# A change to a kernel

A Trainium2 kernel in Tile. Each change is traced through the code before it is run; then its result is given, and at the end why.

## The inputs

From the reference program:

~~~python
D_MODEL = 1024
BATCH = 1
SEQ = 512
DEPTH = 2
N_MIXERS = 3
N_SSD_LAYERS = (DEPTH + 2) // N_MIXERS
N_S5_LAYERS = (DEPTH + 1) // N_MIXERS
N_DSA_LAYERS = DEPTH // N_MIXERS
NORM_EPS = 1e-6
FFN_DIM = 2816
SSD_INNER = 2 * D_MODEL
SSD_HEAD_DIM = 64
SSD_HEADS = SSD_INNER // SSD_HEAD_DIM
SSD_GROUPS = 8
SSD_HEADS_PER_GROUP = SSD_HEADS // SSD_GROUPS
SSD_STATE = 128
SSD_CONV = 4
SSD_CONV_DIM = SSD_INNER + 2 * SSD_GROUPS * SSD_STATE
SSD_PROJ = SSD_INNER + SSD_CONV_DIM + SSD_HEADS
SCAN_CHUNK_MAX = 256
S5_GROUP_WIDTH = 16
S5_GROUPS = D_MODEL // S5_GROUP_WIDTH
S5_STATE = 64
ATTN_HEADS = 16
ATTN_HEAD_DIM = D_MODEL // ATTN_HEADS
IDX_HEADS = 8
IDX_DIM = 64
TOPK_MAX = 256
QUERY_BLOCK = 128
ROPE_THETA = 10000.0
DSA_Q = ATTN_HEADS * ATTN_HEAD_DIM
DSA_PROJ = DSA_SPLITS[-1] + IDX_HEADS
kernel_name = "hybrid_ssd_s5_dsa_macaron"
~~~

The reference program's inputs, by name, type and shape:

~~~text
x: float32 [1, 512, 1024]
ffn1_norm: float32 [2, 1024]
ffn1_w_in: float32 [2, 1024, 5632]
ffn1_w_out: float32 [2, 2816, 1024]
mix_norm: float32 [2, 1024]
ffn2_norm: float32 [2, 1024]
ffn2_w_in: float32 [2, 1024, 5632]
ffn2_w_out: float32 [2, 2816, 1024]
ssd_in_proj: float32 [1, 1024, 6176]
ssd_conv_w: float32 [1, 4, 4096]
ssd_conv_b: float32 [1, 4096]
ssd_dt_bias: float32 [1, 32]
ssd_a_log: float32 [1, 32]
ssd_d: float32 [1, 32]
ssd_gate_norm: float32 [1, 2048]
ssd_out_proj: float32 [1, 2048, 1024]
s5_b_re: float32 [1, 64, 64, 16]
s5_b_im: float32 [1, 64, 64, 16]
s5_c_re: float32 [1, 64, 16, 64]
s5_c_im: float32 [1, 64, 16, 64]
s5_lam_re: float32 [1, 64, 64]
s5_lam_im: float32 [1, 64, 64]
s5_log_step: float32 [1, 64]
s5_d: float32 [1, 1024]
s5_glu_w: float32 [1, 1024, 2048]
s5_glu_b: float32 [1, 2048]
dsa_in_proj: float32 [0, 1024, 1736]
dsa_out_proj: float32 [0, 1024, 1024]
final_norm: float32 [1024]
~~~

## The kernel

This version passes the check below. Parts that the changes do not touch are left out, as marked.

~~~python
import math
from contextlib import ExitStack
import concourse.bass as bass
import concourse.tile as tile
from concourse import mybir
from concourse.masks import make_identity
from concourse._compat import with_exitstack
F32 = mybir.dt.float32
F32R = mybir.dt.float32r
I32 = mybir.dt.int32
AF = mybir.ActivationFunctionType
OP = mybir.AluOpType
AX = mybir.AxisListType
T = 512
D = 1024
KD = 8
FF = 2816
FT = 22
PARTS = ((0, 8), (8, 15), (15, 22))
NG = 8
EPS = 1e-6
MAGIC = 12582912.0
MAN = {mybir.EngineType.PE}
STAGES = ["f1_0", "ssd", "f2_0", "f1_1", "s5", "f2_1"]
@with_exitstack
def trunk_kernel(ctx, tc, x, ffn1_norm, ffn1_w_in, ffn1_w_out, mix_norm, ffn2_norm, ffn2_w_in, ffn2_w_out,
                 ssd_in_proj, ssd_conv_w, ssd_conv_b, ssd_dt_bias, ssd_a_log, ssd_d, ssd_gate_norm, ssd_out_proj,
                 s5_b_re, s5_b_im, s5_c_re, s5_c_im, s5_lam_re, s5_lam_im, s5_log_step, s5_d, s5_glu_w, s5_glu_b,
                 final_norm, out):
    nc = tc.nc
    V, S, G, PE = nc.vector, nc.scalar, nc.gpsimd, nc.tensor
    const = ctx.enter_context(tc.tile_pool(name="const", bufs=1))
    wpool = ctx.enter_context(tc.tile_pool(name="wpool", bufs=3))
    hpool = ctx.enter_context(tc.tile_pool(name="hpool", bufs=8))
    work = ctx.enter_context(tc.tile_pool(name="work", bufs=2))
    psum = ctx.enter_context(tc.tile_pool(name="psum", bufs=4, space=bass.MemoryType.PSUM))
    dram = ctx.enter_context(tc.tile_pool(name="dram", bufs=1, space=bass.MemoryType.DRAM))
    def mm_ps():
        return psum.tile([128, 512], F32, tag="mm", name="mm", bufs=4)
    def aux_ps():
        return psum.tile([128, 512], F32, tag="aux", name="aux", bufs=4)
    def rows_ap(src, r0, n, w=128):
        return bass.AP(tensor=src.tensor, offset=src.offset + r0 * w, ap=[[w, n], [1, w]])
    ident = const.tile([128, 128], F32, name="ident")
    G.memset(ident, 0.0)
    make_identity(nc, ident)
    identr = const.tile([128, 128], F32R, name="identr")
    V.tensor_copy(identr, ident)
    ones = const.tile([128, 128], F32, name="ones")
    V.memset(ones, 1.0)
    kmask = const.tile([128, 16], F32, name="kmask")
    V.tensor_reduce(kmask, ident.rearrange("p (k q) -> p k q", q=8), axis=AX.X, op=OP.add)
    qres = const.tile([128, 8], F32, name="qres")
    V.tensor_reduce(qres, ident.rearrange("p (k q) -> p q k", q=8), axis=AX.X, op=OP.add)
    qsel = const.tile([128, 128], F32, name="qsel")
    V.tensor_copy(qsel.rearrange("p (c q) -> p c q", q=8), qres[:, None, :].to_broadcast([128, 16, 8]))
    xT = [const.tile([128, T], F32, name=f"xT{d}") for d in range(KD)]
    xin_es = ExitStack()
    xin = xin_es.enter_context(tc.tile_pool(name="xin", bufs=1))
    xt4 = xin.tile([128, 4, D], F32, name="xt4")
    for j in range(4):
        js = slice(j * 256, j * 256 + 256)
        nc.sync.dma_start(xt4[:, :, js], x[0].rearrange("(t p) d -> p t d", p=128)[:, :, js])
    vrow = [xin.tile([n, 128], F32, name=f"vrow{i}") for i, n in enumerate((104, 128, 18, 16))]
    cols = [const.tile([128, v.shape[0]], F32, name=f"cols{i}") for i, v in enumerate(vrow)]
    C = {"f1": (3, 0), "cw": (1, 0), "sd": (2, 0), "dtb": (2, 16), "al": (2, 17)}
    def cols_of(i):
        n = vrow[i].shape[0]
        p = aux_ps()
        PE.transpose(p[:, :n], vrow[i], ident[0:n, 0:n])
        V.tensor_copy(cols[i], p[:, :n])
    nc.scalar.dma_start(vrow[3], rows_ap(ffn1_norm, 0, 16))
    cols_of(3)
    r = 0
    for nm, src, n in (("mix", mix_norm, 16), ("f2", ffn2_norm, 16), ("fin", final_norm, 8),
                       ("gn", ssd_gate_norm, 16), ("cb", ssd_conv_b, 32), ("gb", s5_glu_b, 16)):
        G.dma_start(vrow[0][r:r + n], rows_ap(src, 0, n))
        C[nm] = (0, r)
        r += n
    G.dma_start(vrow[1], rows_ap(ssd_conv_w, 0, 128))
    sdr = xin.tile([16, 2], F32, name="sdr")
    G.dma_start(sdr, rows_ap(ssd_d, 0, 16, 2))
    V.tensor_copy(vrow[2][0:16].rearrange("a (h p) -> a h p", p=64), sdr[:, :, None].to_broadcast([16, 2, 64]))
    for i, src in enumerate((ssd_dt_bias, ssd_a_log)):
        G.dma_start(vrow[2][16 + i:17 + i].rearrange("a (q h) -> a q h", q=4),
                    bass.AP(tensor=src.tensor, offset=src.offset, ap=[[32, 1], [0, 4], [1, 32]]))
    def col(nm, j=0, n=1):
        i, r0 = C[nm]
        return cols[i][:, r0 + j:r0 + j + n]
    def newton_rsqrt(ps4, n, scale):
        v = work.tile([128, 16], F32, name="nw_v")[:, :n]
        hv = work.tile([128, 16], F32, name="nw_h")[:, :n]
        y = work.tile([128, 16], F32, name="nw_y")[:, :n]
        a = work.tile([128, 16], F32, name="nw_a")[:, :n]
        V.tensor_scalar(v, ps4, scale, EPS, op0=OP.mult, op1=OP.add)
        V.tensor_scalar(hv, v, -0.5, None, op0=OP.mult)
        V.tensor_scalar(a.bitcast(I32), v.bitcast(I32), 1, None, op0=OP.logical_shift_right)
        V.tensor_scalar(y.bitcast(I32), a.bitcast(I32), -1, 0x5f3759df, op0=OP.mult, op1=OP.add)
        for _ in range(3):
            V.tensor_tensor(a, y, y, op=OP.mult)
            V.tensor_tensor(a, a, hv, op=OP.mult)
            V.scalar_tensor_tensor(y, a, 1.5, y, op0=OP.add, op1=OP.mult)
        return y
    def compact_sum(accs, p=None, first=True, last=True):
        p = p or aux_ps()
        for i, acc in enumerate(accs):
            for c in range(4):
                for q in range(4):
                    PE.matmul(p[q * 32:(q + 1) * 32, c:c + 1], acc[:, c * 128 + q * 32:c * 128 + q * 32 + 32],
                              ones[:, 0:1], start=first and i == 0 and c == 0, stop=last and i == len(accs) - 1,
                              skip_group_check=True)
        return p
    def bcast_rows(y4):
        p = aux_ps()
        for c in range(4):
            PE.transpose(p[:, c * 128:(c + 1) * 128], y4[:, c:c + 1].to_broadcast([128, 128]), ident)
        return p
    class Prep:
        def __init__(self, kind, gain, sink=None):
            self.kind, self.gain, self.sink = kind, gain, sink
            self.H, self.L = [None] * KD, [None] * KD
            self.acc = None
        def square(self, d):
            sq = work.tile([128, T], F32, name="sq")
            S.activation(sq, xT[d], AF.Square)
            if d == 0:
                self.acc = work.tile([128, T], F32, name="acc", bufs=1)
                V.tensor_copy(self.acc, sq)
            elif d < KD - 1:
                V.tensor_tensor(self.acc, self.acc, sq, op=OP.add)
            else:
                self.ps = compact_sum([self.acc, sq])
        def take(self, d):
            g = col(self.gain[0], self.gain[1] + d)
            if self.kind == "hilo":
                h = hpool.tile([128, T], F32R, name="hH")
                S.activation(h, xT[d], AF.Copy, scale=g)
                lo = hpool.tile([128, T], F32R, name="hL")
                V.scalar_tensor_tensor(lo, xT[d], g, h.bitcast(F32), op0=OP.mult, op1=OP.subtract)
                self.H[d], self.L[d] = h, lo
                self.square(d)
            else:
                self.square(d)
                self.sink(d, g)
        def finish(self):
            self.y4 = newton_rsqrt(self.ps[:, 0:4], 4, 1.0 / D)
            if self.kind == "hilo":
                self.rbc = work.tile([128, T], F32, name="rbc")
                S.copy(self.rbc, bcast_rows(self.y4))
    def load_w(src, kt, eng=None):
        st = wpool.tile([128, KD, 128], F32, name="wst", bufs=4)[:, :kt]
        (eng or nc.sync).dma_start(st, src.rearrange("(k p) c -> p k c", p=128))
        return split_w(st, kt)
    def split_w(st, kt):
        hi = wpool.tile([128, KD, 128], F32R, name="whi", bufs=3)[:, :kt]
        S.copy(hi, st)
        lo = wpool.tile([128, KD, 128], F32R, name="wlo", bufs=3)[:, :kt]
        V.tensor_tensor(lo, st, hi.bitcast(F32), op=OP.subtract)
        return hi, lo
    def proj(ps, w, H, L, first=True, last=True):
        hi, lo = w
        n = len(H)
        for k in range(n):
            PE.matmul(ps, hi[:, k], H[k], start=first and k == 0, stop=False)
            PE.matmul(ps, hi[:, k], L[k], start=False, stop=False)
            PE.matmul(ps, lo[:, k], H[k], start=False, stop=last and k == n - 1)
    def ffn(pr, w_in, w_out, nxt, fill=()):
        fill = list(fill)
        def pop():
            if fill:
                fill.pop(0)()
        with tc.tile_pool(name="ffn", bufs=2) as fp:
            for a, b in PARTS:
                AH, AL = [], []
                for f in range(a, b):
# ... lines 176 to 180 left out
                    gt = fp.tile([128, T], F32, name="gt")
                    V.tensor_tensor(gt, pg, pr.rbc, op=OP.mult)
                    S.activation(gt, gt, AF.Silu)
                    up = fp.tile([128, T], F32, name="up")
                    V.tensor_tensor(up, pu, pr.rbc, op=OP.mult)
                    V.tensor_tensor(up, up, gt, op=OP.mult)
                    ah = fp.tile([128, T], F32R, name="ah", bufs=8)
                    S.copy(ah, up)
                    al = fp.tile([128, T], F32R, name="al", bufs=8)
                    V.tensor_tensor(al, up, ah.bitcast(F32), op=OP.subtract)
# ... lines 191 to 193 left out
                for d in range(KD):
# ... lines 195 to 199 left out
                    pop()
            while fill:
                fill.pop(0)()
        nxt.finish()
    def ssd(pr, nxt):
        w_in, w_out = ssd_in_proj[0], ssd_out_proj[0]
        with ExitStack() as es:
            sc = es.enter_context(tc.tile_pool(name="ssdc", bufs=1))
            sp = es.enter_context(tc.tile_pool(name="ssd", bufs=2))
            wd = wpool.tile([128, KD, 128], F32, name="wst", bufs=4)
# ... lines 210 to 214 left out
            v = sp.tile([128, T], F32, name="y")
            V.tensor_tensor(v, pd, pr.rbc, op=OP.mult)
            V.tensor_scalar(v, v, col("dtb"), None, op0=OP.add)
            ax = sp.tile([128, T], F32, name="m")
            V.scalar_tensor_tensor(ax, v, -1.0, v, op0=OP.mult, op1=OP.max)
            ex = sp.tile([128, T], F32, name="m")
            S.activation(ex, ax, AF.Exp, scale=-1.0)
            w1 = sp.tile([128, T], F32, name="cv")
            V.tensor_scalar(w1, ex, 1.0, None, op0=OP.add)
            ln = sp.tile([128, T], F32, name="y")
            S.activation(ln, w1, AF.Ln)
            rw = sp.tile([128, T], F32, name="m")
# ... lines 227 to 229 left out
            dt = sp.tile([128, T], F32, name="m")
            V.scalar_tensor_tensor(dt, v, 0.0, ln, op0=OP.max, op1=OP.add)
            V.tensor_tensor(dt, dt, w1, op=OP.subtract)
            acol = sc.tile([128, 1], F32, name="acol")
            S.activation(acol, col("al"), AF.Exp)
            V.tensor_scalar(acol, acol, -1.0, None, op0=OP.mult)
            dA = sp.tile([128, T], F32, name="y")
            V.tensor_scalar(dA, dt, acol, None, op0=OP.mult)
            rst = sp.tile([128, 4, 128], F32, tag="cb", name="rst", bufs=1)
            V.memset(rst, 1.0)
            V.memset(rst[:, :, 0:1], 0.0)
            cs = sp.tile([128, T], F32, name="y")
            V.tensor_tensor_scan(cs, rst.rearrange("p a b -> p (a b)"), dA, 0.0, op0=OP.mult, op1=OP.add)
            cse = sc.tile([128, 4], F32, name="cse")
            V.tensor_copy(cse, cs[:, 127::128])
            ew = sp.tile([128, T], F32, name="cv")
            for c in range(4):
                S.activation(ew[:, c * 128:(c + 1) * 128], cs[:, c * 128:(c + 1) * 128], AF.Exp, scale=-1.0,
                             bias=cse[:, c:c + 1])
            dce = sc.tile([128, 4], F32, name="dce")
            S.activation(dce, cse, AF.Exp)
            pack = sp.tile([128, T], F32, name="m")
            V.tensor_copy(pack[0:32], dt[0:32])
            V.tensor_scalar(pack[32:64], cs[32:64], -1.0, None, op0=OP.mult)
            V.tensor_tensor(pack[64:128], dt[64:128], ew[64:128], op=OP.mult)
            tok = sc.tile([128, 4, 128], F32, name="tok")
            cshl = sc.tile([128, T], F32R, name="cshl")
            S.copy(cshl, cs)
            V.tensor_tensor(cshl[32:64], cs[32:64], cshl[32:64].bitcast(F32), op=OP.subtract)
            sel = sc.tile([128, 32], F32R, name="sel")
            V.memset(sel.bitcast(F32), 0.0)
            V.tensor_copy(sel[0:32], ident[0:32, 0:32])
            V.tensor_copy(sel[32:64], ident[32:64, 32:64])
            mneg = sc.tile([128, 128], F32R, name="mneg")
            mf = sp.tile([128, 128], F32, name="mf", bufs=1)
            G.memset(mf, 0.0)
            G.affine_select(out=mf, in_=mf, compare_op=OP.is_ge, fill=-1e30, base=0, pattern=[[1, 128]],
                            channel_multiplier=-1)
            V.tensor_copy(mneg, mf)
            dd = sp.tile([32, 4, 32], F32, name="dd", bufs=1)
            V.tensor_tensor(dd, ident[0:32, None, 0:32].to_broadcast([32, 4, 32]),
                            dce[0:32, :, None].to_broadcast([32, 4, 32]), op=OP.mult)
            decS = sc.tile([128, 4, 32], F32, name="decS")
            def dt_tok():
                ptk = aux_ps()
                for c in range(4):
                    PE.transpose(ptk[:, c * 128:(c + 1) * 128], pack[:, c * 128:(c + 1) * 128], ident)
                V.tensor_copy(tok.rearrange("p a b -> p (a b)"), ptk)
                pds = aux_ps()
                PE.matmul(pds[:, :128], ones[0:32], dd.rearrange("p a b -> p (a b)"), start=True, stop=True)
                V.tensor_copy(decS.rearrange("p a b -> p (a b)"), pds[:, :128])
            def conv(ct):
                c0 = 2048 + ct * 128
                p = mm_ps()
                proj(p, load_w(w_in[:, c0:c0 + 128], KD), pr.H, pr.L)
                raw = sp.tile([128, T + 4], F32, name="raw")
                G.memset(raw[:, 0:4], 0.0)
                V.tensor_tensor(raw[:, 4:], p, pr.rbc, op=OP.mult)
                cv = sp.tile([128, T], F32, name="cv")
                S.activation(cv, raw[:, 1:T + 1], AF.Copy, scale=col("cw", ct))
                for j in range(1, 4):
                    V.scalar_tensor_tensor(cv, raw[:, 1 + j:T + 1 + j], col("cw", j * 32 + ct), cv, op0=OP.mult,
                                           op1=OP.add)
                return cv
            def silu(cv, ct, nm):
                o = sp.tile([128, T], F32, name=nm)
                S.activation(o, cv, AF.Silu, bias=col("cb", ct))
                return o
            YH, YL = [None] * 16, [None] * 16
            pend = []
            def pop():
                if pend:
                    pend.pop(0)()
            def out_rows(a, b, last=False):
                for d in range(KD):
                    po = mm_ps()
                    proj(po, load_w(w_out[a * 128:b * 128, d * 128:(d + 1) * 128], b - a), YH[a:b], YL[a:b])
                    V.tensor_tensor(xT[d], po, xT[d], op=OP.add)
                    if last:
                        nxt.take(d)
                    pop()
            def gate(ct, nm):
                p = mm_ps()
                proj(p, load_w(w_in[:, ct * 128:(ct + 1) * 128], KD), pr.H, pr.L)
                z = sp.tile([128, T], F32, name="cv")
                V.tensor_tensor(z, p, pr.rbc, op=OP.mult)
                sz = sp.tile([128, T], F32, name=nm)
                S.activation(sz, z, AF.Silu)
                return sz
            def scan(g, BT, CT, XS, SZ):
                st = {}
                def head():
                    pcb = aux_ps()
                    for c in range(4):
                        s = slice(c * 128, (c + 1) * 128)
                        PE.matmul(pcb[:, s], BT[:, s], CT[:, s], start=True, stop=True)
                    st["cb"] = sp.tile([128, T], F32, name="cb", bufs=1)
                    S.copy(st["cb"], pcb)
                    dtx = sp.tile([128, 4, 256], F32, name="dtx", bufs=1)
                    wx = sp.tile([128, 3, 256], F32, name="wx", bufs=1)
                    for c2 in range(2):
                        px = aux_ps()
                        for c in range(2):
                            for e in range(2):
                                PE.transpose(px[:, c * 256 + e * 128:c * 256 + e * 128 + 128],
                                             XS[e][:, (2 * c2 + c) * 128:(2 * c2 + c + 1) * 128], ident)
                        pv = px.rearrange("p (c h k) -> p c h k", c=2, h=4)
                        for dst, o in ((wx, 64), (dtx, 0)):
                            n = min(2, dst.shape[1] - 2 * c2)
                            V.tensor_tensor(dst[:, 2 * c2:2 * c2 + n].rearrange("p c (h k) -> p c h k", h=4), pv[:, :n],
                                            tok[:, 2 * c2:2 * c2 + n, o + 4 * g:o + 4 * g + 4][:, :, :, None]
                                            .to_broadcast([128, n, 4, 64]), op=OP.mult)
                    pbt = aux_ps()
                    for c in range(3):
                        s = slice(c * 128, (c + 1) * 128)
                        PE.transpose(pbt[:, s], BT[:, s], ident)
                    btok = sp.tile([128, 384], F32, name="btok", bufs=1)
                    S.copy(btok, pbt[:, :384])
                    st["dtx"], st["wx"], st["bt"] = dtx, wx, btok
                def states():
                    SS = [None] * 4
                    pst = [aux_ps() for _ in range(2)]
                    pst = [pst[0][:, 0:256], pst[0][:, 256:512], pst[1][:, 0:256]]
                    for c in range(3):
                        PE.matmul(pst[c], st["bt"][:, c * 128:(c + 1) * 128], st["wx"][:, c], start=True, stop=True)
                    for c in range(3):
                        sn = sp.tile([128, 256], F32, name=f"st{c + 1}", bufs=1)
                        if c == 0:
                            V.tensor_copy(sn, pst[c])
                        else:
                            V.tensor_tensor(sn.rearrange("p (h k) -> p h k", h=4),
                                            SS[c].rearrange("p (h k) -> p h k", h=4),
                                            decS[:, c, 4 * g:4 * g + 4][:, :, None].to_broadcast([128, 4, 64]),
                                            op=OP.mult)
                            V.tensor_tensor(sn, sn, pst[c], op=OP.add)
                        SS[c + 1] = sn
                    st["SS"] = SS
                def decay(e):
                    M = []
                    for hh in range(2):
                        h = 4 * g + 2 * e + hh
                        pE = aux_ps()
                        PE.matmul(pE, sel[:, h:h + 1].to_broadcast([128, 128]), cshl, start=True, stop=False)
                        PE.matmul(pE, identr, mneg[:, None, :].to_broadcast([128, 4, 128]), start=False, stop=True)
                        m = sp.tile([128, T], F32, name="m")
                        for c in range(4):
                            s = slice(c * 128, (c + 1) * 128)
                            S.activation(m[:, s], pE[:, s], AF.Exp, bias=tok[:, c, 32 + h:33 + h])
                        V.tensor_tensor(m, m, st["cb"], op=OP.mult)
                        M.append(m)
                    st["M", e] = M
                def outp(e):
                    M = st["M", e]
                    selp = sp.tile([128, 2, 64], F32R, name="selp")
                    h0 = 4 * g + 2 * e
                    V.tensor_copy(selp, sel[:, h0:h0 + 2].bitcast(F32)[:, :, None].to_broadcast([128, 2, 64]))
                    pe_ = mm_ps()
                    PE.matmul(pe_, selp.rearrange("p a b -> p (a b)"), cshl, start=True, stop=True)
                    ecs = sp.tile([128, T], F32, name="ecs")
                    S.activation(ecs[:, 128:], pe_[:, 128:], AF.Exp)
                    po = aux_ps()
                    for c in range(1, 4):
                        s = slice(c * 128, (c + 1) * 128)
                        PE.matmul(po[:, s], st["SS"][c][:, e * 128:(e + 1) * 128], CT[:, s], start=True, stop=True)
                    V.tensor_tensor(ecs[:, 128:], ecs[:, 128:], po[:, 128:], op=OP.mult)
                    py = aux_ps()
                    for c in range(4):
                        for hh in range(2):
                            s = slice(c * 128, (c + 1) * 128)
                            k0 = (2 * e + hh) * 64
                            PE.matmul(py[hh * 64:(hh + 1) * 64, s], st["dtx"][:, c, k0:k0 + 64], M[hh][:, s], start=True,
                                      stop=True)
                    y = sp.tile([128, T], F32, name="y")
                    V.scalar_tensor_tensor(y, XS[e], col("sd", 2 * g + e), py, op0=OP.mult, op1=OP.add)
                    V.tensor_tensor(y[:, 128:], y[:, 128:], ecs[:, 128:], op=OP.add)
                    V.tensor_tensor(y, y, SZ[e], op=OP.mult)
                    sq = work.tile([128, T], F32, name="sq")
                    S.activation(sq, y, AF.Square)
                    st["y", e], st["sq", e] = y, sq
                def norm():
                    st["r"] = newton_rsqrt(compact_sum([st["sq", 0], st["sq", 1]])[:, 0:4], 4, 1.0 / 256)
                def final():
                    pb = bcast_rows(st["r"])
                    for e in range(2):
                        yn = st["y", e]
                        V.scalar_tensor_tensor(yn, yn, col("gn", 2 * g + e), pb, op0=OP.mult, op1=OP.mult)
                        yh = sp.tile([128, T], F32R, name="yh", bufs=8)
                        S.copy(yh, yn)
                        yl = sp.tile([128, T], F32R, name="yl", bufs=8)
                        V.tensor_tensor(yl, yn, yh.bitcast(F32), op=OP.subtract)
                        YH[2 * g + e], YL[2 * g + e] = yh, yl
                def both(*fs):
                    return lambda: [f() for f in fs]
                return both(head, *fin), [both(states, lambda: decay(0)), both(lambda: outp(0), lambda: decay(1)),
                                          lambda: outp(1), lambda: None, norm], final
            pend += [lambda: None] * 4 + [dt_tok]
            fin = []
            for g in range(NG):
                BT = silu(conv(16 + g), 16 + g, "BT")
                pop()
                CT = silu(conv(24 + g), 24 + g, "CT")
                pop()
                XS, SZ = [], []
                for e in range(2):
                    XS.append(silu(conv(2 * g + e), 2 * g + e, f"xs{e}"))
                    pop()
                for e in range(2):
                    SZ.append(gate(2 * g + e, f"sz{e}"))
                    if e == 0:
                        pop()
                while pend:
# ... lines 441 to 451 left out
            while pend:
                pop()
            out_rows(12, 16, last=True)
        nxt.finish()
    s5 = {}
    def s5_setup(pp, part):
        if part == 0:
            s5["H"] = dram.tile([128, 64, 128], F32, name="d_H")
            s5["P"] = dram.tile([128, 64, 256], F32, name="d_P")
            s5["t"] = [dram.tile([128, 2, 8, 64], F32, name=f"d_t{i}") for i in range(8)]
        d_H, d_P, d_t = s5["H"], s5["P"], s5["t"]
        st = {}
        def sm(nm, n=64):
            return pp.tile([128, n], F32, name="p_" + nm, bufs=1)
        def tt(o, a, b, op):
            V.tensor_tensor(o, a, b, op=op)
        def expf(o, src):
            a, n, r_, t = sm("ea"), sm("en"), sm("er"), sm("et")
            V.tensor_scalar(a, src, -87.0, 88.0, op0=OP.max, op1=OP.min)
            V.tensor_scalar(n, a, 1.4426950408889634, MAGIC, op0=OP.mult, op1=OP.add)
            V.tensor_scalar(n, n, -MAGIC, None, op0=OP.add)
# ... lines 473 to 484 left out
        def load():
            st["step"] = sm("step")
            G.dma_start(st["step"], bass.AP(tensor=s5_log_step.tensor, offset=s5_log_step.offset, ap=[[0, 128], [1, 64]]))
            lrow = pp.tile([64, 2, 2, 64], F32, name="p_lrow", bufs=1)
# ... lines 489 to 492 left out
            for i in range(2):
                PE.transpose(p[:, i * 64:(i + 1) * 64], lrow[:, i].rearrange("g a b -> g (a b)"), ident[0:64, 0:64])
            st["lr"], st["li"] = sm("lr"), sm("li")
            V.tensor_copy(st["lr"], p[:, 0:64])
            V.tensor_copy(st["li"], p[:, 64:128])
            sg = pp.tile([128, 2], F32, name="p_sg", bufs=1)
# ... lines 499 to 502 left out
        def load_bc(i):
            gs = slice(i * 8, i * 8 + 8)
            for nm, top, bot in (("B1", s5_b_re, s5_b_im), ("B2", s5_b_im, s5_b_re)):
                st[nm, i] = pp.tile([128, 8, 16], F32, name="p_" + nm, bufs=2)
# ... lines 507 to 509 left out
            crow = pp.tile([128, 3, 64], F32, name="p_crow", bufs=2)
# ... lines 511 to 513 left out
            for j in range(2):
                PE.transpose(p[:, j * 128:(j + 1) * 128], crow[:, j:j + 2].rearrange("g a b -> g (a b)"), ident)
            st["C", i] = pp.tile([128, 2, 8, 16], F32, name="p_C", bufs=2)
            S.copy(st["C", i].rearrange("p a g c -> p (a g c)"), p[:, 0:256])
        def load_d():
            drow = pp.tile([64, 16], F32, name="p_drow", bufs=1)
            G.dma_start(drow, s5_d[0].rearrange("(g c) -> g c", c=16))
            p = aux_ps()
            PE.transpose(p[0:16, 0:64], drow, ident[0:64, 0:64])
            dT = pp.tile([16, 64], F32, name="p_dT", bufs=1)
            V.tensor_copy(dT, p[0:16, 0:64])
            st["dT"] = dT
            zz = pp.tile([16, 112], F32, name="p_zz", bufs=1)
            G.memset(zz, 0.0)
            ov = d_P.rearrange("(c q) g m -> q c g m", q=8)
            for q in range(1, 8):
                G.dma_start(ov[q, :, :, 128:128 + 16 * q], zz[:, None, 0:16 * q].to_broadcast([16, 64, 16 * q]))
        def lam():
            lr, li, step = st["lr"], st["li"], st["step"]
# ... lines 533 to 539 left out
            for cst in (6.28125, 0.0019340515136718750, 1.2556659e-6):
                V.scalar_tensor_tensor(th, n, -cst, th, op0=OP.mult, op1=OP.add)
            V.tensor_scalar(th, th, 3.1415925, -3.1415925, op0=OP.min, op1=OP.max)
            S.activation(s, th, AF.Sin)
            S.activation(sh, th, AF.Sin, scale=0.5)
# ... lines 545 to 559 left out
            PR = pp.tile([128, 9, 64], F32, name="p_PR", bufs=1)
            PI = pp.tile([128, 9, 64], F32, name="p_PI", bufs=1)
# ... lines 562 to 565 left out
            tA = pp.tile([128, 8, 64], F32, name="p_tA", bufs=1)
            def cmul(oR, oI, aR, aI, bR, bI, t_):
                tt(oR, aR, bR, OP.mult)
                tt(t_, aI, bI, OP.mult)
                tt(oR, oR, t_, OP.subtract)
                tt(oI, aR, bI, OP.mult)
                tt(t_, aI, bR, OP.mult)
                tt(oI, oI, t_, OP.add)
            yield
            for w in (1, 2, 4):
                bR = PR[:, w:w + 1].to_broadcast([128, w, 64])
                bI = PI[:, w:w + 1].to_broadcast([128, w, 64])
                cmul(PR[:, w + 1:2 * w + 1], PI[:, w + 1:2 * w + 1], PR[:, 1:w + 1], PI[:, 1:w + 1], bR, bI, tA[:, :w])
            yield
# ... lines 580 to 595 left out
            ER = pp.tile([128, 8, 64], F32, tag="p_w", name="p_ER", bufs=5)
            EI = pp.tile([128, 8, 64], F32, tag="p_w", name="p_EI", bufs=5)
            cmul(ER, EI, PR[:, 0:8], PI[:, 0:8], c0r[:, None, :].to_broadcast([128, 8, 64]),
                 c0i[:, None, :].to_broadcast([128, 8, 64]), tA)
            for nm, e in (("ER", ER), ("EI", EI)):
                st[nm] = pp.tile([128, 64, 8], F32, name="p_r" + nm, bufs=1)
# ... lines 602 to 606 left out
            s5["rho"] = const.tile([128, 64], F32, name="rho")
            V.tensor_copy(s5["rho"], ea)
            V.tensor_scalar(s, s, st["sg"][:, 0:1], None, op0=OP.mult)
            def usq(cc, ss):
                tt(t, cc, ss, OP.mult)
                tt(cc, cc, cc, OP.mult)
                tt(d1, ss, ss, OP.mult)
                tt(den, cc, d1, OP.add)
                tt(cc, cc, d1, OP.subtract)
                V.tensor_scalar(den, den, -1.0, 2.0, op0=OP.mult, op1=OP.add)
                tt(cc, cc, den, OP.mult)
                V.scalar_tensor_tensor(ss, t, 2.0, den, op0=OP.mult, op1=OP.mult)
            for _ in range(3):
                usq(c, s)
            UC = pp.tile([128, 6, 64], F32, name="p_UC", bufs=1)
            US = pp.tile([128, 2, 6, 64], F32, name="p_US", bufs=1)
# ... lines 623 to 633 left out
        def tables(i):
            gs = slice(i * 8, i * 8 + 8)
            cs = pp.tile([128, 2, 8, 64], F32, name="p_cs", bufs=2)
            tb = pp.tile([128, 2, 8, 32], F32, name="p_tb", bufs=1)
            V.memset(cs[:, 0, :, 0:1], 1.0)
            V.memset(cs[:, 1, :, 0:1], 0.0)
            for j in range(6):
                w = 1 << j
                shp = [128, 2, 8, w]
                bR = st["UC"][:, j, gs][:, None, :, None].to_broadcast(shp)
                bI = st["US"][:, :, j, gs][:, :, :, None].to_broadcast(shp)
                a_ = cs[:, :, :, 0:w]
                sw = bass.AP(tensor=cs.tensor, offset=cs.offset + 512, ap=[list(cs.ap[0]), [-512, 2], [64, 8], [1, w]])
# ... lines 647 to 651 left out
        def ops(i):
            gs = slice(i * 4, i * 4 + 4)
            Ht = pp.tile([128, 4, 16, 8], F32, tag="p_w", name="p_Ht", bufs=5)
            t2 = pp.tile([128, 4, 9, 16], F32, tag="p_w", name="p_t2", bufs=5)
            def bm(a, m):
                return a[:, :, gs].rearrange("p m g -> p g m")[:, :, :, None].to_broadcast([128, 4, m, 16])
            def bc(a, m):
                return a[:, :, None, :].to_broadcast([128, 4, m, 16])
            def be(a):
                return a[:, gs][:, :, None, :].to_broadcast([128, 4, 16, 8])
            def bb(a):
                return a[:, :, :, None].to_broadcast([128, 4, 16, 8])
            if i % 2 == 0:
                load_bc(i // 2)
# ... lines 666 to 672 left out
            G9 = pp.tile([128, 4, 9, 16], F32, tag="p_w", name="p_G9", bufs=5)
# ... lines 674 to 677 left out
        def ops_pe(i):
# ... lines 679 to 683 left out
            for g in range(4):
                PE.transpose(p[:, g * 128:(g + 1) * 128], Ht[:, g].rearrange("p c q -> p (c q)"), ident)
            hs = pp.tile([128, 4, 128], F32, tag="p_w", name="p_hs", bufs=5)
            S.copy(hs.rearrange("p a b -> p (a b)"), p)
            nc.scalar.dma_start(d_H[:, gs, :], hs)
            p = aux_ps()
            for g in range(4):
                PE.matmul(p[0:16, g * 128:(g + 1) * 128], Ht[:, g, :, 7], G9[:, g, 0:8].rearrange("p m c -> p (m c)"),
                          start=True, stop=True)
            if i % 2 == 0:
                st["ks"] = pp.tile([16, 8, 128], F32, name="p_ks", bufs=1)
            ks = st["ks"]
            S.copy(ks[:, h4].rearrange("p a b -> p (a b)"), p[0:16])
            for g in range(4):
                kg = ks[:, i % 2 * 4 + g, 0:16]
                V.scalar_tensor_tensor(kg, ident[0:16, 0:16], st["dT"][:, 4 * i + g:4 * i + g + 1], kg,
                                       op0=OP.mult, op1=OP.add)
            if i % 2 == 1:
# ... lines 702 to 705 left out
        def save():
            for nm in keep:
                s5[nm] = dram.tile(list(st[nm].shape), F32, name="d_" + nm)
                G.dma_start(s5[nm], st[nm])
        def restore():
            for nm, n in zip(keep, (576, 576, 512, 512)):
                t_ = pp.tile([128, n], F32, name="p_" + nm, bufs=1)
                v = s5[nm]
                st[nm] = t_.rearrange("p (a b) -> p a b", a=v.shape[1])
                nc.sync.dma_start(st[nm], v)
            load_d()
# ... lines 717 to 723 left out
    def s5_sink(d, g):
        hp = s5["up"].tile([128, 8, 64], F32, name="s5u")
        S.activation(hp.rearrange("p q k -> p k q"), xT[d].rearrange("p (k q) -> p k q", q=8), AF.Copy, scale=g)
        if "u" not in s5:
            s5["u"] = [dram.tile([128, 8, 64], F32, name=f"d_u{i}") for i in range(KD)]
        nc.scalar.dma_start(s5["u"][d], hp)
# ... lines 730 to 732 left out
    def in_ops(i):
        if i not in s5_in:
            sp = s5["op"]
            U = sp.tile([128, 8, 64], F32, name="U", bufs=4)
            H = sp.tile([128, 8, 128], F32, name="opH", bufs=2)
            nc.sync.dma_start(H, s5["H"][:, gs8(i)])
            nc.sync.dma_start(U, s5["u"][i].rearrange("(g c) q k -> (c q) g k", c=16))
            tb = sp.tile([128, 2, 8, 64], F32, name="tb", bufs=3)
            nc.sync.dma_start(tb, s5["t"][i])
            s5_in[i] = U, H, tb
        return s5_in[i]
    def out_ops(i, h):
        if (i, h) not in s5_out:
            P_ = s5["op"].tile([128, 4, 256], F32, name="opP", bufs=5)
            nc.sync.dma_start(P_, s5["P"][:, i * 8 + h * 4:i * 8 + h * 4 + 4])
            s5_out[i, h] = P_
        return s5_out[i, h]
    NR = 2
    res = {}
    def glu_cols(j):
        c0 = (j % 2) * D + (j // 2) * 128
        return s5_glu_w[0, :, c0:c0 + 128]
    def res_w(j):
        st = wpool.tile([128, KD, 128], F32, name="wst", bufs=4)
        nc.sync.dma_start(st, glu_cols(j).rearrange("(k p) c -> p k c", p=128))
        hi = [hpool.tile([128, 4, 128], F32R, tag="hH", name="hH") for _ in range(2)]
        lo = [hpool.tile([128, 4, 128], F32R, tag="hL", name="hL") for _ in range(2)]
        for i in range(2):
            S.copy(hi[i], st[:, 4 * i:4 * i + 4])
            V.tensor_tensor(lo[i], st[:, 4 * i:4 * i + 4], hi[i].bitcast(F32), op=OP.subtract)
        res[j] = (hi, lo)
    def s5_stage(pr, nxt):
        with ExitStack() as es:
            sp = es.enter_context(tc.tile_pool(name="s5", bufs=2))
            rm = s5["op"].tile([128, 4, 16], F32, name="rm", bufs=1)
            V.tensor_tensor(rm, kmask[:, None, :].to_broadcast([128, 4, 16]),
                            pr.y4[:, :, None].to_broadcast([128, 4, 16]), op=OP.mult)
            p = aux_ps()
            PE.matmul(p[:, 0:64], qsel, rm.rearrange("p a b -> p (a b)"), start=True, stop=True)
            rL = s5["op"].tile([128, 64], F32, name="rL", bufs=1)
            V.tensor_copy(rL, p[:, 0:64])
            GH, GL = [None] * KD, [None] * KD
            def scan(i):
                U, W, tb = in_ops(i)
                V.tensor_tensor(U, U, rL[:, None, :].to_broadcast([128, 8, 64]), op=OP.mult)
                rh = sp.tile([128, 8, 64], F32, name="rh", bufs=1)
                G.memset(rh[:, :, 0:1], 0.0)
                G.tensor_copy(rh[:, :, 1:], s5["rho"][:, gs8(i)][:, :, None].to_broadcast([128, 8, 63]))
                pb = aux_ps()
                for g in range(8):
                    s = slice(g * 64, g * 64 + 64)
                    for hf in range(2):
                        m = slice(hf * 64, hf * 64 + 64)
                        PE.matmul(pb[m, s], W[:, g, m], U[:, g], start=True, stop=True)
                z1 = sp.tile([128, T], F32, name="z1", bufs=1)
                z2 = sp.tile([128, 8, 64], F32, name="z2")
                S.copy(fl(z2)[0:64], pb[64:128])
                S.copy(fl(z2)[64:128], pb[0:64])
                V.tensor_tensor(z1, pb, fl(tb[:, 0]), op=OP.mult)
                V.tensor_tensor(fl(z2), fl(z2), fl(tb[:, 1]), op=OP.mult)
                V.tensor_tensor(z1, z1, fl(z2), op=OP.add)
                z = sp.tile([128, 8, 64], F32, name="z", bufs=1)
                V.tensor_tensor_scan(fl(z), fl(rh), z1, 0.0, op0=OP.mult, op1=OP.add)
                v1 = sp.tile([128, 8, 64], F32, name="v1")
                v2 = sp.tile([128, 8, 64], F32, name="z2")
                G.memset(v1[:, :, 0:1], 0.0)
                S.copy(v2[0:64, :, 1:64], z[64:128, :, 0:63])
                S.copy(v2[64:128, :, 1:64], z[0:64, :, 0:63])
                V.tensor_tensor(v1[:, :, 1:64], z[:, :, 0:63], tb[:, 0, :, 0:63], op=OP.mult)
                V.tensor_tensor(v2[:, :, 1:64], v2[:, :, 1:64], tb[:, 1, :, 0:63], op=OP.mult)
                V.tensor_tensor(v1[:, :, 1:64], v1[:, :, 1:64], v2[:, :, 1:64], op=OP.subtract)
                return U, v1
            def mix(i, ins, gy):
                for h in range(2):
                    py = aux_ps()
                    for w, first in ((128, True), (0, False)):
                        for g in range(4):
                            for e in range(2):
                                PE.matmul(py[e * 64:e * 64 + 64, g * 128:g * 128 + 128], ins[e][0 if first else 1][:, h * 4 + g],
                                          out_ops(i + e, h)[:, g, w:w + 128], start=first and g == 0,
                                          stop=not first and g == 3, skip_group_check=True)
                    S.activation(gy[:, :, h * 4:h * 4 + 4].rearrange("p q g c -> p g q c"),
                                 py.rearrange("p (g q c) -> p g q c", g=4, q=8), AF.Gelu_apprx_tanh)
            def channels(i, gy):
                for e in range(2):
                    GH[i + e] = sp.tile([128, T], F32R, name="gh", bufs=8)
                    GL[i + e] = sp.tile([128, T], F32R, name="gl", bufs=8)
                for h in range(2):
                    pt = aux_ps()
                    for q in range(4):
                        PE.transpose(pt[:, q * 128:q * 128 + 128], gy[:, h * 4 + q].rearrange("p g c -> p (g c)"), ident)
                    pv = pt.rearrange("p (q e k) -> p q e k", q=4, e=2)
                    for e in range(2):
                        gh, gl = [t_[i + e][:, h * 256:h * 256 + 256].rearrange("p (q k) -> p q k", q=4) for t_ in (GH, GL)]
                        S.copy(gh, pv[:, :, e])
                        V.tensor_tensor(gl, pv[:, :, e], gh.bitcast(F32), op=OP.subtract)
            rps = [mm_ps() for _ in range(2 * NR)]
            def glu_k(i):
                for j in range(2 * NR):
                    hi, lo = res[j]
                    proj(rps[j], (hi[i // 4][:, i % 4:i % 4 + 1], lo[i // 4][:, i % 4:i % 4 + 1]), GH[i:i + 1],
                         GL[i:i + 1], first=i == 0, last=i == KD - 1)
            def glu_out(d, pv, pg):
                sg = sp.tile([128, T], F32, tag="z2", name="sg")
                S.activation(sg, pg, AF.Sigmoid, bias=col("gb", 8 + d))
                V.scalar_tensor_tensor(sg, pv, col("gb", d), sg, op0=OP.add, op1=OP.mult)
                xv = xT[d].rearrange("p (k q) -> p q k", q=8)
                V.tensor_tensor(xv, xv, sg.rearrange("p (q k) -> p q k", q=8), op=OP.add)
                nxt.take(d)
            ins = {}
            for i in range(0, KD + 2, 2):
                if i < KD:
                    ins[i] = scan(i), scan(i + 1)
                if i:
                    gy = sp.tile([128, 8, 8, 16], F32, name="gy", bufs=1)
# ... lines 848 to 854 left out
            n0 = KD - 2
            proj(p0, [w_[:, :n0] for w_ in w0], GH[:n0], GL[:n0], last=False)
            for i in (KD - 2, KD - 1):
                glu_k(i)
            proj(p0, [w_[:, n0:] for w_ in w0], GH[n0:], GL[n0:], first=False)
            for d in range(NR):
                glu_out(d, rps[2 * d], rps[2 * d + 1])
# ... lines 862 to 872 left out
    def fin_sink(d, g):
        if "o" not in fin:
            fin["o"] = fin["p"].tile([128, 4, D], F32, name="fo", bufs=1)
        xg = fin["p"].tile([128, T], F32, name="xg")
        S.activation(xg, xT[d], AF.Copy, scale=g)
        p = aux_ps()
        for t in range(4):
            PE.transpose(p[:, t * 128:(t + 1) * 128], xg[:, t * 128:(t + 1) * 128], ident)
        V.tensor_copy(fin["o"][:, :, d * 128:(d + 1) * 128], p.rearrange("p (t c) -> p t c", t=4))
    op_es, up_es = ExitStack(), ExitStack()
    def prep_for(st):
        if st is None:
            fin["p"] = ctx.enter_context(tc.tile_pool(name="fin", bufs=2))
            return Prep("final", ("fin", 0), fin_sink)
        if st == "ssd":
            return Prep("hilo", ("mix", 0))
        if st == "s5":
            s5["op"] = op_es.enter_context(tc.tile_pool(name="s5op", bufs=2))
            s5["up"] = up_es.enter_context(tc.tile_pool(name="s5u", bufs=2))
            return Prep("s5", ("mix", 8), s5_sink)
        L = int(st[-1])
        return Prep("hilo", (st[:2], 8 * L))
# ... lines 895 to 897 left out
    for d in range(KD):
        p = aux_ps()
        for t in range(4):
            PE.transpose(p[:, t * 128:(t + 1) * 128], xt4[:, t, d * 128:(d + 1) * 128], ident)
        V.tensor_copy(xT[d], p)
        prep.take(d)
# ... lines 904 to 910 left out
        before = [s for s in stages[:stages.index("s5")] if s[0] == "f"]
        s5_pre = before[-3:-1]
    for i, s in enumerate(stages[:-1]):
# ... lines 914 to 922 left out
        else:
            L = int(s[-1])
            wi, wo = (ffn1_w_in, ffn1_w_out) if s[:2] == "f1" else (ffn2_w_in, ffn2_w_out)
            if s in s5_pre:
                with tc.tile_pool(name="pre", bufs=2) as pp:
                    ffn(pr, wi[L], wo[L], nxt, fill=s5_setup(pp, s5_pre.index(s)))
            elif stages[i + 1] == "s5":
                fill = [lambda: None] * 46
                for j in range(2):
                    for h in range(2):
                        fill[24 + 4 * h + 2 * j] = lambda j=j, h=h: out_ops(j, h)
                for j in range(2):
                    fill[40 + 2 * j] = lambda j=j: in_ops(j)
                fill[44] = lambda: out_ops(2, 0)
                for j in range(2 * NR):
                    fill[39 + 2 * j] = lambda j=j: res_w(j)
                ffn(pr, wi[L], wo[L], nxt, fill=fill)
                up_es.close()
            else:
# ... lines 942 to 945 left out
_INS = ["x", "ffn1_norm", "ffn1_w_in", "ffn1_w_out", "mix_norm", "ffn2_norm", "ffn2_w_in", "ffn2_w_out",
# ... lines 947 to 949 left out
_OUTS = [((1, 512, 1024), "float32")]
def kernel(**inputs):
# ... lines 952 to 955 left out
    from concourse.bass_utils import run_bass_kernel_spmd as _run
    nc = _bacc.Bacc("TRN2", target_bir_lowering=False, num_devices=1)
    arrays, args = {}, []
    for name in _INS:
        a = _np.ascontiguousarray(inputs[name])
        arrays[f"in_{name}_dram"] = a
        args.append(nc.dram_tensor(f"in_{name}_dram", a.shape, _mybir.dt.from_np(a.dtype), kind="ExternalInput").ap())
    for i, (shape, dtype) in enumerate(_OUTS):
        dt = _mybir.dt.from_np(_np.dtype(dtype))
        args.append(nc.dram_tensor(f"out_{i}_dram", shape, dt, kind="ExternalOutput").ap())
    with _tile.TileContext(nc, schedule_with_timeline_sim=True) as tc:
        trunk_kernel(tc, *args)
    r = _run(nc, [arrays], core_ids=[0])
    return r.results[0]["out_0_dram"]
~~~

## The check

Each version is built for the chip and then run in the instruction-level simulator with its race detector on. The run must end, and the outputs must be finite and agree with the reference within bounds. A version can fail by a data race, a semaphore race, a deadlock, NaN or inf, wrong values, a read of memory that it has not written, or a refusal by the build. The simulator fills memory that was never written with NaN and refuses most reads of bytes that still belong to an earlier tile. Tile gives a tile its slot at its first write; tiles of one tag take their slots in the order in which the code first writes them, while other ready work may be reordered; a deadlock over slots is found when the kernel is built.

## Change 1, to the kernel above

~~~diff
--- before.py
+++ after.py
@@ -44,8 +44,6 @@
     ident = const.tile([128, 128], F32, name="ident")
     G.memset(ident, 0.0)
     make_identity(nc, ident)
-    identr = const.tile([128, 128], F32R, name="identr")
-    V.tensor_copy(identr, ident)
     ones = const.tile([128, 128], F32, name="ones")
     V.memset(ones, 1.0)
     kmask = const.tile([128, 16], F32, name="kmask")
@@ -260,12 +258,10 @@
             V.memset(sel.bitcast(F32), 0.0)
             V.tensor_copy(sel[0:32], ident[0:32, 0:32])
             V.tensor_copy(sel[32:64], ident[32:64, 32:64])
-            mneg = sc.tile([128, 128], F32R, name="mneg")
-            mf = sp.tile([128, 128], F32, name="mf", bufs=1)
-            G.memset(mf, 0.0)
-            G.affine_select(out=mf, in_=mf, compare_op=OP.is_ge, fill=-1e30, base=0, pattern=[[1, 128]],
+            tri = sc.tile([128, 128], F32, name="tri")
+            G.memset(tri, 1.0)
+            G.affine_select(out=tri, in_=tri, compare_op=OP.is_ge, fill=0.0, base=0, pattern=[[1, 128]],
                             channel_multiplier=-1)
-            V.tensor_copy(mneg, mf)
             dd = sp.tile([32, 4, 32], F32, name="dd", bufs=1)
             V.tensor_tensor(dd, ident[0:32, None, 0:32].to_broadcast([32, 4, 32]),
                             dce[0:32, :, None].to_broadcast([32, 4, 32]), op=OP.mult)
@@ -324,7 +320,8 @@
                         s = slice(c * 128, (c + 1) * 128)
                         PE.matmul(pcb[:, s], BT[:, s], CT[:, s], start=True, stop=True)
                     st["cb"] = sp.tile([128, T], F32, name="cb", bufs=1)
-                    S.copy(st["cb"], pcb)
+                    V.tensor_tensor(st["cb"].rearrange("p (c t) -> p c t", c=4), pcb.rearrange("p (c t) -> p c t", c=4),
+                                    tri[:, None, :].to_broadcast([128, 4, 128]), op=OP.mult)
                     dtx = sp.tile([128, 4, 256], F32, name="dtx", bufs=1)
                     wx = sp.tile([128, 3, 256], F32, name="wx", bufs=1)
                     for c2 in range(2):
@@ -369,13 +366,12 @@
                     for hh in range(2):
                         h = 4 * g + 2 * e + hh
                         pE = aux_ps()
-                        PE.matmul(pE, sel[:, h:h + 1].to_broadcast([128, 128]), cshl, start=True, stop=False)
-                        PE.matmul(pE, identr, mneg[:, None, :].to_broadcast([128, 4, 128]), start=False, stop=True)
+                        PE.matmul(pE, sel[:, h:h + 1].to_broadcast([128, 128]), cshl, start=True, stop=True)
                         m = sp.tile([128, T], F32, name="m")
                         for c in range(4):
                             s = slice(c * 128, (c + 1) * 128)
                             S.activation(m[:, s], pE[:, s], AF.Exp, bias=tok[:, c, 32 + h:33 + h])
-                        V.tensor_tensor(m, m, st["cb"], op=OP.mult)
+                        V.scalar_tensor_tensor(m, m, 3e38, st["cb"], op0=OP.min, op1=OP.mult)
                         M.append(m)
                     st["M", e] = M
                 def outp(e):
@@ -406,8 +402,10 @@
                     sq = work.tile([128, T], F32, name="sq")
                     S.activation(sq, y, AF.Square)
                     st["y", e], st["sq", e] = y, sq
+                    if e == 1:
+                        V.tensor_tensor(sq, sq, st["sq", 0], op=OP.add)
                 def norm():
-                    st["r"] = newton_rsqrt(compact_sum([st["sq", 0], st["sq", 1]])[:, 0:4], 4, 1.0 / 256)
+                    st["r"] = newton_rsqrt(compact_sum([st["sq", 1]])[:, 0:4], 4, 1.0 / 256)
                 def final():
                     pb = bcast_rows(st["r"])
                     for e in range(2):
~~~

### Trace

1. The diff, hunk by hunk.
   - Constants: the tile `identr` (F32R, pool `const`) and its copy go away.
   - ssd setup: `mneg` and `mf` go; `tri` (F32 [128,128], pool `sc`) is made by `G.memset` and `G.affine_select`.
   - `head`: `st["cb"]` (tag `cb`, bufs=1) was an S copy of `pcb`; now V multiplies `pcb` (tag `aux`) by `tri`.
   - `decay`: the second matmul into `pE` goes and the first gets `stop=True`. The V multiply becomes min with 3e38, then mult.
   - `outp`: for e == 1, V adds `st["sq", 0]` into `sq` in place.
   - `norm`: `compact_sum` receives one accumulator instead of two.

2. Do removed names have readers left? In the printed lines `identr` and `mneg` were read only by the deleted matmul in `decay`, and `mf` only by the deleted `G.affine_select` (in place) and the copy into `mneg`. Left-out lines cannot be checked. Storage per partition falls: 3 x 512 bytes go and 512 come, so no space sum is needed.

3. Does `tri` have the right orientation? `pattern=[[1, 128]]`, `channel_multiplier=-1`, base 0 gives the value j - p. At p=0 every j keeps 1.0. At p=64, j=63 gives -1 and takes the fill 0.0, while j=64 gives 0 and stays 1.0. At p=127 only j=127 stays. In `pcb[:, s]`, `matmul(pcb[:, s], BT[:, s], CT[:, s])` puts the source token on the partition and the target token on the free axis. Target >= source is therefore kept, the same triangle that the old 0 / -1e30 fill kept.

4. Who writes `tri` before `head` reads it? Memset and select both write all 128 partitions on G. The select reads the partitions it writes, so each Q7 core reads only its own share of the memset. The V read is a cross-engine dependency between tile accesses, which gets its semaphore automatically. `sc` has bufs=1 and the name is used once, so no later tile takes the slot while the stage is open. This closes.

5. Is the new V instruction in `head` legal? The output is [128,4,128] in SBUF, in0 is `pcb` in PSUM viewed [128,4,128], and in1 is `tri[:, None, :].to_broadcast([128, 4, 128])` in SBUF. That is one PSUM tensor input, within the limit of one that the Trainium skill's "PSUM" page gives for VectorE. The SBUF input starts at partition 0. All 512 columns of `pcb` are written by the four matmuls, c=0 at 0:128, c=1 at 128:256, c=3 at 384:512, each with start=True. A start for c=1 clears bits and not data, and nothing accumulates, so the earlier blocks survive.

6. Does moving the `cb` write from S to V bring a slot cycle? The slot's earlier owner is `rst`, last read by the scan that forms `cs`, which precedes on V. For g=1 the earlier owner is g=0's `cb`, last read in `decay(1)` for hh=1. That V instruction waits for S exponentials, which wait for PE on `pE`; none of them needs the next `cb`. In the printed order of one group, `head` comes before `states` and `decay(0)`. The draining loop between groups is partly left out, but its order of calls is not altered, and the V write needs nothing from a later call. No cycle appears from the printed lines.

7. Is `pE` complete with one matmul? `PE.matmul(pE, sel[:, h:h + 1].to_broadcast([128, 128]), cshl, start=True, stop=True)` covers 128 partitions by 512 columns, one bank. The start clears the bits over the bank's quadrants and overwrites. For h=0, `sel` has ones at rows 0 and 32, so `pE` holds the high plus low part of `cs` for head 0. For h=31 they are rows 31 and 63. Rows 64 to 127 of `cshl` are finite and meet zeros. The removed term was 0 in the kept triangle, so those values are unchanged.

8. What does the exponential give in the discarded triangle? The argument is cs[target] - cs[source] with target < source. `dA` is dt times a negative number, so `cs` falls within a chunk and the argument is positive. Can it exceed about 88? It can sum up to 127 steps of |dA|; the drawn values of `a_log` and `dt_bias` are not printed, so +inf in `m` is possible. The next line is `V.scalar_tensor_tensor(m, m, 3e38, st["cb"], op0=OP.min, op1=OP.mult)`. The minimum turns +inf into 3e38, which fits fp32 (maximum about 3.4e38). Then 3e38 x 0 = 0, since `cb` there is a finite `pcb` times exactly 0.0. No inf x 0 is formed. The Trainium skill gives Exp at +Inf as +Inf; for a large finite argument either inf or a saturated value passes the minimum.

9. Could the argument itself be NaN, or the kept side reach the clamp? `cs` and `tok` are finite. On the kept side the argument is at most about 0, including the diagonal with a small split error, so `m` is near 1 or below and the minimum does nothing. What remains is whether the checker objects to a transient +inf written by S before the clamp. The printed lines do not settle that; the stated requirement is finite outputs, while inf on the way is a named class of failure.

10. Is the in-place use of `m` sound? Output and in0 are identical patterns, and `m` is fully written by four S instructions, c=0 to 3. The read follows through dependencies. The tag has 2 slots: `decay(0)` takes both, `outp(0)` reads both in its matmuls, then `decay(1)` takes them again, as before.

11. Do the two `sq` tiles live together? Tag `sq` in `work` has bufs=2. `outp(0)` writes one, `outp(1)` the other. The add `V.tensor_tensor(sq, sq, st["sq", 0], op=OP.add)` reads both and frees the first earlier than before. `Prep.square` draws on the same tag only from `nxt.take` in the last `out_rows(12, 16, last=True)`, after pending work is emptied. S writes `sq`, V adds, PE reads afterwards: all are tile dependencies. This closes.

12. Does `compact_sum` with one accumulator give the sum? For c=0, q=0 to 3 use start=True and stop=True, each on its own 32-partition quadrant, column 0. For c=1, start=False; the bits in that quadrant at column 1 are clear from the c=0 start, so it overwrites. c=3 does likewise. A stop before a start=False matmul to another column already arose in the second accumulator round (c=0 stopped, then c=1), and the call carries `skip_group_check=True`; stop has no effect on the bits. Each column sums 128 partitions of sq0+sq1, hence 256 channels, and `1.0 / 256` still fits. Only rounding differs.

13. Weighing. Mask, orientation, accumulation, slots and operand rules all close. The riskiest new value is the unmasked exponential, closed arithmetically by the `OP.min` with 3e38 before the multiply by an exact zero. The residual risk is a checker that rejects a transient inf, should the inputs decay fast enough. The forecast is a pass, with NaN or inf on the way as the main alternative.

Verdict before the run: it passes the check (chance of passing: 82 in 100).

### Result

The version produced NaN or inf.

~~~text
NonfiniteError: dt.float32@aux_3738_set:[[512, 128], [1, 128]]_acted has 72 nonfinite elements, 0.439453125%
~~~

## Trying a fix

Step 9 found it: S writes +inf before the clamp. The message names a 128 by 128 `aux` slice after activation, matching one chunk of `pE`; 72 of 16384 elements are 0.439453125%. The limit must act on the exponent, before `AF.Exp`, since `OP.min` on `m` comes too late.

~~~diff
--- before.py
+++ after.py
@@ -371,6 +371,7 @@
                         for c in range(4):
                             s = slice(c * 128, (c + 1) * 128)
-                            S.activation(m[:, s], pE[:, s], AF.Exp, bias=tok[:, c, 32 + h:33 + h])
-                        V.scalar_tensor_tensor(m, m, 3e38, st["cb"], op0=OP.min, op1=OP.mult)
+                            V.tensor_scalar(m[:, s], pE[:, s], tok[:, c, 32 + h:33 + h], 0.0, op0=OP.add, op1=OP.min)
+                        S.activation(m, m, AF.Exp)
+                        V.tensor_tensor(m, m, st["cb"], op=OP.mult)
                         M.append(m)
                     st["M", e] = M
~~~

Every exponent is now at most 0, so `m` stays at most about 1 and the zeros of `tri` still remove the discarded triangle. Kept exponents are at most 0 apart from rounding. The new risks are four V writes per head, which now take the `m` slot and free `pE`, and a pointer scalar beside an immediate. The slot waits still point to earlier work, so a pass is likely. Chance of passing: 91 in 100.

The patched version passed the check.

The run confirms that bounding the exponent before `AF.Exp` removes the nonfinite activation; the patched version was not run on a chip. It cures the overflow and keeps `tri` and the single matmul into `pE`. It gives up the bias fused into the Exp and the clamp at 3e38, and adds four V instructions per head. The try's "Step 9 found it" is too strong: that step left the question open.

## Why change 1 failed

Under this check an activation result must itself be finite; the rule comes from the message, and no later instruction can repair what S has written. Before the change the second matmul into `pE` protected these lines: it added `-1e30` in the discarded triangle ahead of the Exp, which then gave 0.

On a chip likely only the checker objects (not run): the Trainium skill's "ScalarE: Activation LUTs" gives Exp of +Inf as +Inf, and a minimum followed by a multiply with an exact zero should give 0.

The trace in hindsight. Step 8 found the overflow, then closed it with "No inf x 0 is formed", which answers for the product and not for the value S has already written. Step 9 asked the right question, whether the checker "objects to a transient +inf", and left it open. Step 13 then discounted it and forecast a pass, although inf on the way was a listed way to fail.

The printed code pointed further. `cs` accumulates up to 127 decay steps between two tokens of a chunk, and the kernel before the change spent an extra matmul per head to put `-1e30` in `pE` before Exp. The clamp at 3e38 makes sense only if very large values or infinities are expected. The drawn inputs were not printed, so the size was not certain, but the evidence favoured a failure.

On recount the orientation of `tri`, the single PSUM input in `head`, and `compact_sum` with one accumulator hold. All three, and the summed `sq` of steps 11 and 12, also stand in the patched version, which passed.

To carry over. When a mask moves from before an Exp to after it, bound the argument on the discarded side: under this checker a later min or multiply by zero does not excuse an infinity that the activation already produced.
